# A change to a kernel

A Trainium2 kernel in raw Bass for eight cores. Each change is traced through the code before it is run; then its result is given, and at the end why.

## The inputs

From the reference program:

~~~python
D_MODEL = 1024
BATCH = 8
SEQ = 2048
DEPTH = 4
DEC_BATCH = 128
DEC_SEQ = 4
PAST_LEN = 16384
PAGE_SIZE = 128
N_MIXERS = 2
N_CONV = (DEPTH + 1) // 2
N_POOL = DEPTH // 2
CONV_W = 3
POOL_WINDOWS = (2, 4, 8, 16)
N_POOL_GROUPS = len(POOL_WINDOWS)
POOL_GROUP = D_MODEL // N_POOL_GROUPS
POOL_HIST = max(POOL_WINDOWS) - 1
D_FF = 2816
N_NORMS = 6
EPS = 1e-6
kernel_name = "macaron_conv_pool_hybrid_step"
def setup_inputs(seed: int = 0) -> dict:
    key = jax.random.key(seed)
    ks = jax.random.split(key, 14)
    f32 = jnp.float32
    nrm = lambda k, shape, sc: jax.random.normal(k, shape, f32) * sc
    return {
        "x_prompt": nrm(ks[0], (BATCH, SEQ, D_MODEL), 1.0),
        "x_sample": nrm(ks[1], (DEC_BATCH, DEC_SEQ, D_MODEL), 1.0),
        "state_conv": nrm(ks[2], (N_CONV, DEC_BATCH, CONV_W - 1, D_MODEL), 1.0),
        "state_pool": nrm(ks[3], (N_POOL, DEC_BATCH, POOL_HIST, D_MODEL), 1.0),
        "norm_gains": 1.0 + nrm(ks[4], (DEPTH, N_NORMS, D_MODEL), 0.1),
        "ffn_w_gate": nrm(ks[5], (DEPTH, 2, D_MODEL, D_FF), D_MODEL ** -0.5),
        "ffn_w_up": nrm(ks[6], (DEPTH, 2, D_MODEL, D_FF), D_MODEL ** -0.5),
        "ffn_w_down": nrm(ks[7], (DEPTH, 2, D_FF, D_MODEL), D_FF ** -0.5),
        "conv_w_in": nrm(ks[8], (N_CONV, D_MODEL, 3 * D_MODEL), D_MODEL ** -0.5),
        "conv_kernel": nrm(ks[9], (N_CONV, CONV_W, D_MODEL), CONV_W ** -0.5),
        "conv_w_out": nrm(ks[10], (N_CONV, D_MODEL, D_MODEL), D_MODEL ** -0.5),
        "pool_w_group": nrm(ks[11], (N_POOL, N_POOL_GROUPS, POOL_GROUP, POOL_GROUP), POOL_GROUP ** -0.5),
        "pool_scale": 1.0 + nrm(ks[12], (N_POOL, D_MODEL), 0.1),
    }
~~~

## The kernel

This version passes the check below. Parts that the changes do not touch are left out, as marked.

~~~python
import collections
import numpy as np
import concourse.bass as bass
import concourse.mybir as mybir
from concourse.bass_utils import run_bass_kernel_spmd
F32 = mybir.dt.float32
BF16 = mybir.dt.bfloat16
AF = mybir.ActivationFunctionType
ALU = mybir.AluOpType
D = 1024
DFF = 2816
NCH = 8
NFC = 22
SEQ = 2048
NSQ = 16
NSM = NSQ * 4
NTOK = SEQ + NSM
TS = 424
NT = 5
LAST = NT - 1
NPL = SEQ - LAST * TS
HIST = 15
SW = NSQ * 19
NGU = 8
NDN = 8
GUW = 2048
DNW = 1024
SLOTW = GUW + DNW
GMAX = 6
NBIG = 7
NRS = 3
EPS = 1e-6
N_CORES = 8
N_LAYERS = 4
N_SLOTS = 4 * 44 + 2 * 11 + 2 * 1
TW = NCH * TS
TABLE_NS = 1283.0
LOAD_NS = 11000.0
def mm_ns(w):
    return 2.4 + w / 2.4
def dve_ns(n):
    return 160.0 + n / 0.96
def act_ns(n):
    return 172.0 + n / 1.2
def pool_ns(n):
    return 154.0 + 2.27 * n
class Prog:
    def __init__(self, nc):
        self.nc = nc
        self.eng = {}
        for name in ("pe", "act", "dve", "pool", "sp"):
            self.eng[name] = dict(sem=nc.alloc_semaphore("s_" + name), count=0, waited={}, ops=[])
# ... lines 53 to 55 left out
        self.final_tokens = {}
        self.free = {n: 0.0 for n in self.eng}
        self.est_w = collections.defaultdict(float)
        self.est_r = collections.defaultdict(float)
        self.est_q = collections.defaultdict(float)
        self.table = "silu"
    def dma_sem(self, name):
        s = self.nc.alloc_semaphore(name)
        self.dma_cnt[s.num] = 0
        return s
    def ready(self, reads, writes):
        t = 0.0
        for r in reads:
            t = max(t, self.est_w[r])
        for w in writes:
            t = max(t, self.est_w[w], self.est_r[w])
        return t
    def op(self, eng, fn, reads=(), writes=(), cost=500.0, dma_sem=None, final=False, table=None, queue=None):
        e = self.eng[eng]
        deps = {}
        def add(tok):
            if tok is None:
                return
            k = tok[0].num
            if k not in deps or deps[k][1] < tok[1]:
                deps[k] = tok
        for r in reads:
            add(self.lastw.get(r))
        for w in writes:
            add(self.lastw.get(w))
            for tok in self.readers.get(w, {}).values():
                add(tok)
        waits = []
        for k, (sem, val) in deps.items():
            if eng == "pe" and sem is e["sem"]:
                continue
            if e["waited"].get(k, 0) >= val:
                continue
            e["waited"][k] = val
            waits.append((sem, val))
        if dma_sem is not None:
            self.dma_cnt[dma_sem.num] += 16
            tok = (dma_sem, self.dma_cnt[dma_sem.num])
            inc = (dma_sem, 16)
        else:
            e["count"] += 1
            tok = (e["sem"], e["count"])
            inc = (e["sem"], 1)
        e["ops"].append((waits, fn, inc))
        start = max(self.free[eng], self.ready(reads, writes))
        if table is not None and table != self.table:
            self.table = table
            start = max(self.free[eng] + TABLE_NS, start)
        if dma_sem is not None:
            self.free[eng] = start + 60.0
        else:
            self.free[eng] = start + cost
        if eng == "pool" and dma_sem is None and cost > 600.0:
            self.free["dve"] = max(self.free["dve"], start) + 0.55 * cost
        end = start + cost + 60.0
        if queue is not None:
            begin = max(start, self.est_q[queue])
            self.est_q[queue] = begin + cost
            end = begin + cost + 2500.0
        for r in reads:
            self.readers.setdefault(r, {})[tok[0].num] = tok
            self.est_r[r] = max(self.est_r[r], end)
        for w in writes:
            self.lastw[w] = tok
            self.readers[w] = {}
            self.est_w[w] = end
            self.est_r[w] = 0.0
        if final:
            self.final_tokens[tok[0].num] = tok
        return tok
    def emit(self):
        nc = self.nc
        finals = list(self.final_tokens.values())
        class FirstWait:
            def __init__(self, h):
                self._h = h
                self._pend = None
            def __getattr__(self, name):
                attr = getattr(self._h, name)
                if not callable(attr):
                    return attr
                def g(*a, **k):
                    ins = attr(*a, **k)
                    if self._pend is not None and hasattr(ins, "_wait_ge"):
                        s_, v_ = self._pend
                        self._pend = None
                        ins._wait_ge(s_, v_)
                    return ins
                return g
        def replay(name, h):
            px = FirstWait(h)
            for waits, fn, inc in self.eng[name]["ops"]:
                for s, v in waits[:-1]:
                    h.wait_ge(s, v)
                px._pend = waits[-1] if waits else None
                ins = fn(px)
                assert px._pend is None
                ins.then_inc(inc[0], inc[1])
        with nc.Block() as block:
            @block.tensor
            def _(h):
                replay("pe", h)
            @block.scalar
            def _(h):
                replay("act", h)
            @block.vector
            def _(h):
                replay("dve", h)
            @block.gpsimd
            def _(h):
                replay("pool", h)
            @block.sync
            def _(h):
                replay("sp", h)
                for s, v in finals:
                    h.wait_ge(s, v)
class Chain:
    def __init__(self):
        self.items = collections.deque()
    def op(self, eng, fn, reads=(), writes=(), **kw):
        self.items.append(("ops", [(eng, fn, list(reads), list(writes), kw)]))
    def group(self, ops):
        self.items.append(("ops", ops))
    def mark(self, m):
        self.items.append(("mark", m))
    def need(self, m):
        self.items.append(("need", m))
    def call(self, fn):
        self.items.append(("call", fn))
    def take(self, box):
        self.items.append(("take", box))
class Sched:
    SLACK = {"pe": 0.0, "act": 1200.0, "dve": 3000.0, "pool": 3000.0, "sp": 4000.0}
    AHEAD = {"pe": -300.0, "act": 1500.0, "dve": 1500.0, "pool": 1500.0, "sp": 6000.0}
    def __init__(self, P):
        self.P = P
        self.chains = []
        self.done = set()
        self.floor = 0.0
        self.free_slots = None
    def now(self):
        return max(self.P.free["pe"], self.floor)
    def step(self, ch, forced):
        P = self.P
# ... lines 205 to 223 left out
        return True
    def pump(self):
        for ch in self.chains:
            while ch.items and self.step(ch, False):
                pass
        self.chains = [c for c in self.chains if c.items]
    def force(self):
        for ch in self.chains:
            if not ch.items:
                continue
            kind, what = ch.items[0]
            if (kind == "need" and what not in self.done) or (kind == "take" and not self.free_slots):
                continue
            self.floor = max(self.floor, self.start_of(ch))
            assert self.step(ch, True)
            self.pump()
            return
        assert False, [c.items[0] for c in self.chains if c.items]
    def require(self, marker):
        self.pump()
        while marker not in self.done:
            self.force()
    def flush(self):
        self.pump()
        while self.chains:
            self.force()
def build_program():
    nc = bass.Bass("TRN2", target_bir_lowering=False)
    P = Prog(nc)
    S = Sched(P)
    x_in = nc.dram_tensor("x_in", [NT, 128, TW], F32, kind="ExternalInput").ap()
    sconv = nc.dram_tensor("sconv", [2, 128, NCH * NSQ * 2], F32, kind="ExternalInput").ap()
    spool = nc.dram_tensor("spool", [2, 128, NCH * SW], F32, kind="ExternalInput").ap()
    sold = nc.dram_tensor("sold", [2, NSQ, HIST, D], F32, kind="ExternalInput").ap()
    wstream = nc.dram_tensor("wstream", [N_SLOTS, 128, SLOTW], F32, kind="ExternalInput").ap()
    params_d = nc.dram_tensor("params", [128, 256], F32, kind="ExternalInput").ap()
    y_o = nc.dram_tensor("y_o", [NT, 128, TW], F32, kind="ExternalOutput").ap()
    cs_p = nc.dram_tensor("cs_p", [2, 128, NCH * 2], F32, kind="ExternalOutput").ap()
    cs_s = nc.dram_tensor("cs_s", [2, 128, NCH * NSQ * 2], F32, kind="ExternalOutput").ap()
    ps_p = nc.dram_tensor("ps_p", [2, 128, NCH * HIST], F32, kind="ExternalOutput").ap()
    ps_n = nc.dram_tensor("ps_n", [2, 128, NCH * NSM], F32, kind="ExternalOutput").ap()
    ps_old = nc.dram_tensor("ps_old", [2, NSQ, HIST - 4, D], F32, kind="ExternalOutput").ap()
    xd = nc.dram_tensor("xd", [NT, 128, TW], F32, kind="Internal").ap()
    hT = nc.alloc_sbuf_tensor("hT", [128, NT, NCH, TS], BF16)
    acc = nc.alloc_sbuf_tensor("acc", [128, NBIG, TW], F32)
    accb = acc.bitcast(BF16).reshape([128, NBIG, 2, NCH, TS])
    acc4 = acc.reshape([128, NBIG, NCH, TS])
    ringg = nc.alloc_sbuf_tensor("ringg", [128, NGU, GUW], BF16)
    ringd = nc.alloc_sbuf_tensor("ringd", [128, NDN, DNW], BF16)
    gt = nc.alloc_sbuf_tensor("gt", [128, 2, GMAX, TS], BF16)
    sa = nc.alloc_sbuf_tensor("sa", [128, 2, TS], F32)
    rs = nc.alloc_sbuf_tensor("rs", [128, NRS, TS], F32)
    ssum = nc.alloc_sbuf_tensor("ssum", [128, 2, TS], F32)
    params = nc.alloc_sbuf_tensor("params_sb", [128, 256], F32)
    ones_bf = nc.alloc_sbuf_tensor("ones_bf", [128, 128], BF16)
    epst = nc.alloc_sbuf_tensor("epst", [128, 2], F32)
    ZW = 2 + NPL + NSQ * 6
    zfw = nc.alloc_sbuf_tensor("zf", [128, 2 * ZW], F32)
    zf = [zfw[:, i * ZW:(i + 1) * ZW] for i in range(2)]
    tbw = nc.alloc_sbuf_tensor("tbw", [128, 1024], F32)
    tb = tbw[:, 0:2 * TS].rearrange("p (i k) -> p i k", i=2)
    pw = tbw.bitcast(BF16)
    zc = nc.alloc_sbuf_tensor("zc", [128, NCH, 2], F32)
    poolh = nc.alloc_sbuf_tensor("poolh", [128, NCH, HIST], F32)
    samp = nc.alloc_sbuf_tensor("samp", [128, NCH * NSM], F32)
    psamp = samp[:, :].rearrange("p (c k) -> p c k", c=NCH)
    csamp = samp[:, 0:NCH * NSQ * 2].rearrange("p (c k) -> p c k", c=NCH)
    chist = samp[:, NCH * NSQ * 2:2 * NCH * NSQ * 2].rearrange("p (c k) -> p c k", c=NCH)
    invc = nc.alloc_sbuf_tensor("invc", [128, 4, 16], F32)
    tmpf = nc.alloc_sbuf_tensor("tmpf", [128, 2, 16], F32)
    psa = [nc.alloc_psum_tensor(f"psa{i}", [128, 512], F32) for i in range(4)]
    pso = [nc.alloc_psum_tensor(f"pso{i}", [128, 512], F32) for i in range(3)]
    pss = nc.alloc_psum_tensor("pss", [128, 512], F32)
    gu_sem = [P.dma_sem(f"gu{i}") for i in range(NGU)]
    dn_sem = [P.dma_sem(f"dn{i}") for i in range(NDN)]
    xl_sem = [P.dma_sem(f"xl{i}") for i in range(NBIG)]
    xst_sem = [P.dma_sem(f"xst{i}") for i in range(NBIG)]
    us_sem = [P.dma_sem(f"us{i}") for i in range(2)]
    misc_sem = P.dma_sem("misc")
    yl_sem = [P.dma_sem(f"yl{i}") for i in range(4)]
    misc2_sem = P.dma_sem("misc2")
    chist_sem = P.dma_sem("chist")
    csp_sem = P.dma_sem("csp")
    css_sem = P.dma_sem("css")
    psp_sem = P.dma_sem("psp")
    psn_sem = P.dma_sem("psn")
    h2h_sem = P.dma_sem("h2h")
    pw_sem = P.dma_sem("pw")
    cnt = {"psa": 0, "pso": 0, "q": 0, "chain": 0}
    def next_psa():
        i = cnt["psa"] % 4
        cnt["psa"] += 1
        return i
    def next_pso():
        i = cnt["pso"] % 3
        cnt["pso"] += 1
        return i
    SUBS = []
    for l in range(N_LAYERS):
        SUBS.append(("ffn", l, 0))
        SUBS.append(("conv" if l % 2 == 0 else "pool", l, 0))
        SUBS.append(("ffn", l, 1))
    HALVES = [tuple(range((NT + 1) // 2)), tuple(range((NT + 1) // 2, NT))]
    LATE = [tuple(range(NT // 2)), tuple(range(NT // 2, NT))]
    sets_of = [LATE if l % 2 and s_ else HALVES for kind, l, s_ in SUBS]
    wbase = []
    base = []
    order = []
    b_ = 0
    for si, (kind, l, s_) in enumerate(SUBS):
        wbase.append(b_)
        base.append(len(order))
        n = {"ffn": NFC, "conv": 11, "pool": 1}[kind]
        if kind != "pool":
            for _ in HALVES:
# ... lines 339 to 341 left out
    class Ring:
        def __init__(self, name, buf, n, lo, hi, sems, cost):
            self.name, self.buf, self.n, self.lo, self.hi, self.sems, self.cost = name, buf, n, lo, hi, sems, cost
            self.issued = 0
            self.rel = set()
            self.ptr = 0
        def issue_one(self, after=()):
            i = self.issued
            s = i % self.n
            P.op("pool", lambda g: g.dma_start(out=self.buf[:, s, :], in_=wstream[order[i], :, self.lo:self.hi]),
                 reads=list(after), writes=[(self.name, s)], dma_sem=self.sems[s], cost=self.cost, queue="sw")
            self.issued += 1
        def can(self):
            return self.issued < min(self.ptr + self.n, len(order))
        def release(self, idxs):
            self.rel.update(idxs)
            while self.ptr in self.rel:
                self.rel.discard(self.ptr)
                self.ptr += 1
            fill()
        def key(self, idx):
            return (self.name, idx % self.n)
    GU = Ring("gu", ringg, NGU, 0, GUW, gu_sem, 3600.0)
    DN = Ring("dn", ringd, NDN, GUW, SLOTW, dn_sem, 1800.0)
    def fill(after=()):
        while True:
            if GU.can() and (GU.issued <= DN.issued or not DN.can()):
                GU.issue_one(after)
            elif DN.can():
                DN.issue_one(after)
            else:
                return
    def wcols(idx, off, n=128):
        if off < GUW:
            return ringg[:, idx % NGU, off:off + n]
        return ringd[:, idx % NDN, off - GUW:off - GUW + n]
    acc_free = collections.deque(range(NBIG))
    S.free_slots = acc_free
    acc_n = {"freed": 0}
    def acc_take():
        if not acc_free:
            S.require(("accfree", acc_n["freed"]))
        return acc_free.popleft()
    def acc_give(a):
        acc_free.append(a)
        S.done.add(("accfree", acc_n["freed"]))
        acc_n["freed"] += 1
    def akeys(a, lo=0, hi=TW):
        return [("acc", a, c) for c in range(lo // TS, (hi - 1) // TS + 1)]
    def hkeys(t, cs=range(NCH)):
        return [("h", c, t) for c in cs]
    def okeys(box, cs=range(NCH)):
        return [("of", box, c) for c in cs]
    def gcol(l, n, c):
        return (l * 6 + n) * 8 + c
    def v4(ap):
        return ap.rearrange("p (s k) -> p s k", k=4)
    def npr_of(t):
        return TS if t < LAST else NPL
    def wid(t):
        return TS if t < LAST else NPL + NSM
    P.op("sp", lambda h: h.dma_start(out=params[:], in_=params_d), writes=[("params",)], dma_sem=misc_sem, cost=3000.0)
    P.op("dve", lambda v: v.memset(ones_bf[:], 1.0), writes=[("ones",)], cost=100.0)
    P.op("dve", lambda v: v.memset(epst[:, 0:1], EPS), writes=[("eps",)], cost=100.0)
    P.op("dve", lambda v: v.memset(epst[:, 1:2], 4.0 * EPS), writes=[("eps",)], cost=100.0)
    for g in range(4):
        w = 2 << g
        P.op("dve", lambda v, g=g, w=w: v.memset(invc[:, g, :], 1.0 / w), writes=[("invc", g)], cost=100.0)
        for i in range(min(w - 1, HIST)):
            P.op("dve", lambda v, g=g, i=i: v.memset(invc[:, g, i:i + 1], 1.0 / (i + 1)), writes=[("invc", g)], cost=100.0)
    amap = {}
    def ch_square(ch, src_fn, skeys_fn, t, fine=False):
        w = wid(t)
        if fine:
            for i in range(4):
                cs = range(i * 2, i * 2 + 2)
                ch.op("act", lambda a, i=i: a.activation(out=hT[:, t, i * 2:i * 2 + 2, 0:w], in_=src_fn(i), func=AF.Square),
                      reads=skeys_fn(cs), writes=hkeys(t, cs), cost=act_ns(2 * w))
            return
        for half in range(2):
            cs = range(half * 4, half * 4 + 4)
            ch.op("act", lambda a, half=half: a.activation(out=hT[:, t, half * 4:half * 4 + 4, 0:w], in_=src_fn(half), func=AF.Square),
                  reads=skeys_fn(cs), writes=hkeys(t, cs), cost=act_ns(4 * w))
    def ch_stats(ch, t, s, half):
        w = wid(t)
        hv = [hT[:, t, 2 * i:2 * i + 2, 0:w] for i in range(4)]
        sv = ssum[:, :, 0:w]
        kw = dict(cost=dve_ns(2 * w))
        ch.group([
            ("dve", lambda v: v.tensor_tensor(out=sv, in0=hv[0], in1=hv[1], op=ALU.add), hkeys(t), [("ssum",)], kw),
            ("dve", lambda v: v.tensor_tensor(out=sv, in0=sv, in1=hv[2], op=ALU.add), hkeys(t, (4, 5)) + [("ssum",)], [("ssum",)], kw),
            ("dve", lambda v: v.tensor_tensor(out=hv[0], in0=sv, in1=hv[3], op=ALU.add), hkeys(t, (6, 7)) + [("ssum",)], hkeys(t, (0, 1)), kw),
        ])
        def f(pe):
            for c in range(2):
                mm = pe.matmul(pss[:, 0:w], lhsT=ones_bf[:], rhs=hT[:, t, c, 0:w], start=(c == 0), stop=(c == 1))
            return mm
        sc = (4.0 if half else 1.0) / D
        ei = 1 if half else 0
        ch.group([
            ("pe", f, hkeys(t, (0, 1)) + [("ones",)], [("pss",)], dict(cost=2 * mm_ns(w))),
            ("act", lambda a: a.activation(out=pss[:, 0:w], in_=pss[:, 0:w], func=AF.Ln, scale=sc, bias=epst[:, ei:ei + 1]),
             [("pss",), ("eps",)], [("pss",)], dict(cost=act_ns(w) + 65.0, table="lnexp")),
            ("act", lambda a: a.activation(out=rs[:, s, 0:w], in_=pss[:, 0:w], func=AF.Exp, scale=-0.5),
             [("pss",)], [("rs", s)], dict(cost=act_ns(w), table="lnexp")),
        ])
    def ch_post(ch, l, n, t, s, A, X, half, keep=False):
        w = wid(t)
        ch_square(ch, lambda hf: acc4[:, A["a"], hf * 4:hf * 4 + 4, 0:w], lambda cs: okeys(A, cs), t)
        ch_stats(ch, t, s, half)
        for hf in range(2):
            for c in range(hf * 4, hf * 4 + 4):
                gc_ = gcol(l, n, c)
                ch.op("dve", lambda v, c=c, gc_=gc_: v.scalar_tensor_tensor(
                    out=acc4[:, A["a"], c, 0:w], in0=acc4[:, A["a"], c, 0:w], scalar=params[:, gc_:gc_ + 1], in1=rs[:, s, 0:w],
                    op0=ALU.mult, op1=ALU.mult),
                    reads=[("of", A, c), ("rs", s), ("params",)], writes=[("of", A, c)], cost=dve_ns(w) + 40.0)
            cs = range(hf * 4, hf * 4 + 4)
            eng = "dve"
            ch.op(eng, lambda g_, hf=hf: g_.tensor_tensor(
                out=acc4[:, X["a"], hf * 4:hf * 4 + 4, 0:w], in0=acc4[:, X["a"], hf * 4:hf * 4 + 4, 0:w],
                in1=acc4[:, A["a"], hf * 4:hf * 4 + 4, 0:w], op=ALU.add),
                reads=okeys(X, cs) + okeys(A, cs), writes=okeys(X, cs), cost=dve_ns(4 * w) if eng == "dve" else pool_ns(4 * w))
        if not keep:
            ch.call(lambda: acc_give(A["a"]))
    def ch_last(ch, l, n, t, s, A, X):
        w = wid(t)
        ch_square(ch, lambda i: acc4[:, A["a"], i * 2:i * 2 + 2, 0:w], lambda cs: okeys(A, cs), t, True)
        ch_stats(ch, t, s, True)
        for i in range(4):
            cs = range(i * 2, i * 2 + 2)
            for c in cs:
                gc_ = gcol(l, n, c)
                ch.op("dve", lambda v, c=c, gc_=gc_: v.scalar_tensor_tensor(
                    out=acc4[:, A["a"], c, 0:w], in0=acc4[:, A["a"], c, 0:w], scalar=params[:, gc_:gc_ + 1], in1=rs[:, s, 0:w],
                    op0=ALU.mult, op1=ALU.mult),
                    reads=[("of", A, c), ("rs", s), ("params",)], writes=[("of", A, c)], cost=dve_ns(w) + 40.0)
            ch.op("dve", lambda v, i=i: v.tensor_tensor(
                out=acc4[:, X["a"], i * 2:i * 2 + 2, 0:w], in0=acc4[:, X["a"], i * 2:i * 2 + 2, 0:w],
                in1=acc4[:, A["a"], i * 2:i * 2 + 2, 0:w], op=ALU.add),
                reads=okeys(X, cs) + okeys(A, cs), writes=okeys(X, cs), cost=dve_ns(2 * w))
            ch.op("sp", lambda h, i=i: h.dma_start(out=y_o[t, :, i * 2 * TS:(i * 2 + 2) * TS].rearrange("p (c k) -> p c k", c=2),
                                                   in_=acc4[:, X["a"], i * 2:i * 2 + 2, :]),
                  reads=okeys(X, cs), dma_sem=yl_sem[i], final=True, cost=5000.0)
    def ch_load(ch, t, src, after=None):
        X = {}
        ch.take(X)
        if src is x_in and t == 0 and after is None:
            for i, sem in enumerate((misc2_sem, None)):
                cs = range(i * 4, i * 4 + 4)
                ch.op("sp", lambda h, i=i: h.dma_start(
                    out=acc4[:, X["a"], i * 4:i * 4 + 4, :], in_=x_in[t, :, i * 4 * TS:(i + 1) * 4 * TS].rearrange("p (c k) -> p c k", c=4)),
                    writes=okeys(X, cs), dma_sem=sem or (lambda: xl_sem[X["a"]]), cost=5000.0 + 4500.0 * i)
            return X
        if after:
            ch.op("sp", lambda h: h.dma_start(out=acc4[:, X["a"], :, :], in_=src[t].rearrange("p (c k) -> p c k", c=NCH)),
                  reads=okeys(after), writes=okeys(X), dma_sem=lambda: xl_sem[X["a"]], cost=13000.0)
            return X
        ch.op("sp", lambda h: h.dma_start(out=acc4[:, X["a"], :, :], in_=src[t].rearrange("p (c k) -> p c k", c=NCH)),
              reads=[("xd", t)] if src is xd else [], writes=okeys(X), dma_sem=lambda: xl_sem[X["a"]], cost=LOAD_NS)
        return X
    def ch_store(ch, t, X, dst):
        ch.op("sp", lambda h: h.dma_start(out=dst[t].rearrange("p (c k) -> p c k", c=NCH), in_=acc4[:, X["a"], :, :]),
              reads=okeys(X), writes=[("xd", t)], dma_sem=lambda: xst_sem[X["a"]], final=dst is y_o, cost=10000.0)
    def ch_pre(ch, l, n, t, s, X):
        w = wid(t)
        ch_square(ch, lambda hf: acc4[:, X["a"], hf * 4:hf * 4 + 4, 0:w], lambda cs: okeys(X, cs), t)
        ch_stats(ch, t, s, False)
        for c in range(NCH):
            gc_ = gcol(l, n, c)
            ch.op("dve", lambda v, c=c, gc_=gc_: v.scalar_tensor_tensor(
                out=hT[:, t, c, 0:w], in0=acc4[:, X["a"], c, 0:w], scalar=params[:, gc_:gc_ + 1], in1=rs[:, s, 0:w],
                op0=ALU.mult, op1=ALU.mult),
                reads=[("of", X, c), ("rs", s), ("params",)], writes=[("h", c, t)], cost=dve_ns(w) + 40.0)
        ch.call(lambda: acc_give(X["a"]))
    def ch_pool(ch, l, si, t, s, A, X):
        j = l // 2
        npr = npr_of(t)
        W = HIST + npr
        UW = 2 * W
        smp = t == LAST
        U = [0, UW] if not smp else [0, 0]
        a_of = lambda: A["a"]
        A0 = 2 * UW if not smp else UW
        AW = 2 * max(W, SW)
        H = [A0 + AW, A0 + AW + 2 * SW]
        acf = lambda lo, n: acc[:, a_of(), lo:lo + n]
        pair = lambda lo, w_: acf(lo, 2 * w_).rearrange("p (i k) -> p i k", k=w_)
        zfl = lambda n, w_: zfw[:, 0:n].rearrange("p (i k) -> p i k", k=w_)
        aw = lambda lo, hi: [("of", A, c) for c in range(lo // TS, (hi - 1) // TS + 1)]
        uk = lambda i: ("pu", t, i)
        ak = ("pa", t)
# ... lines 534 to 539 left out
        if smp:
            for g in range(2):
                ch.op("sp", lambda h, g=g: h.dma_start(out=acf(H[g], 2 * SW), in_=spool[j, :, g * 2 * SW:(g + 1) * 2 * SW]),
                      writes=[hk(g)] + aw(H[g], H[g] + 2 * SW), dma_sem=us_sem[g], cost=3000.0)
        def windows(src, srck, dst2, tot, w, wn):
            sh = 1
            i = 0
            while sh < w:
                dst, dk = dst2[i % 2]
                lo = 2 * sh - 1
                ch.op("pool", lambda g_, dst=dst, src=src, lo=lo, sh=sh, tot=tot: g_.tensor_tensor(
                    out=dst()[:, :, lo:tot], in0=src()[:, :, lo:tot], in1=src()[:, :, lo - sh:tot - sh], op=ALU.add),
                    reads=srck, writes=dk, cost=pool_ns(2 * tot))
                src, srck = dst, dk
                sh *= 2
                i += 1
            return src, srck
        for g in range(4):
            w = 2 << g
# ... lines 559 to 574 left out
            WA = lambda: pair(A0, W)
            WB = lambda: zfl(UW, W)
# ... lines 577 to 623 left out
        for dc in range(NCH):
            g, dsub = dc // 2, dc % 2
            box = {}
            def fp(pe, g=g, dsub=dsub, box=box):
                for cc in range(2):
                    o_ = (g * 2 + cc) * 256 + dsub * 128
                    mm = pe.matmul(pso[box["io"]][:, 0:wid(t)], lhsT=pw[:, o_:o_ + 128], rhs=hT[:, t, 2 * g + cc, 0:wid(t)],
                                   start=(cc == 0), stop=(cc == 1))
                return mm
            sc = 240 + j * 8 + dc
            ch.items.append(("pool_out", (box, fp, g, dc, sc, t, a_of, wsk_all)))
        if smp:
            ch.op("sp", lambda h: h.dma_start(out=ps_n[j], in_=samp[:, :]),
                  reads=[("samp",), ("chist",)], dma_sem=psn_sem, final=True, cost=3000.0)
            ch.op("sp", lambda h: h.dma_start(out=ps_p[j], in_=poolh[:].rearrange("p c k -> p (c k)")),
                  reads=[("poolh", g) for g in range(4)], dma_sem=psp_sem, final=True, cost=3000.0)
    def resolve(keys):
        out = []
        for k in keys:
            out.append(("acc", k[1]["a"], k[2]) if k[0] == "of" else k)
        return out
    def lazy(kw):
        d = kw.get("dma_sem")
        return dict(kw, dma_sem=d()) if callable(d) else kw
    def start_of(ch):
        kind, what = ch.items[0]
        if kind != "ops":
            return 0.0
        eng, fn, reads, writes, kw = what[0]
        return max(P.ready(resolve(reads), resolve(writes)), P.free[eng]) - S.AHEAD[eng]
    S.start_of = start_of
    step0 = S.step
    def step(ch, forced):
        kind, what = ch.items[0]
        if kind == "take":
            if not acc_free:
                return False
            what["a"] = acc_free.popleft()
            ch.items.popleft()
            return True
        if kind == "pool_out":
            box, fp, g, dc, sc, t, a_of, wsk_all = what
            io = cnt["pso"] % 3
            reads = hkeys(t, (2 * g, 2 * g + 1)) + [("pw",)]
            if not forced:
                if P.ready(reads, [("pso", io)]) > S.now() - 300.0 or P.free["act"] > S.now() + 900.0:
                    return False
            box["io"] = next_pso()
            P.op("pe", fp, reads=reads, writes=[("pso", io)], cost=2 * mm_ns(wid(t)))
            a = a_of()
            P.op("act", lambda e, io=io, dc=dc, sc=sc, a=a: e.activation(out=acc4[:, a, dc, 0:wid(t)], in_=pso[io][:, 0:wid(t)], func=AF.Copy, scale=params[:, sc:sc + 1]),
                 reads=[("pso", io), ("params",)], writes=[("acc", a, dc)] + wsk_all, cost=act_ns(wid(t)) + 30.0)
            ch.items.popleft()
            return True
        if kind == "ops":
            ch.items[0] = ("ops", [(e_, f_, resolve(r_), resolve(w_), lazy(k_)) for e_, f_, r_, w_, k_ in what])
            ok = step0(ch, forced)
            if not ok:
                ch.items[0] = ("ops", what)
            return ok
        return step0(ch, forced)
    S.step = step
    first_x = {}
    def make_chain(si, t):
        kind, l, s_ = SUBS[si] if si >= 0 else (None, 0, 0)
        ch = Chain()
        k = cnt["chain"]
        cnt["chain"] += 1
        s = k % NRS
        if k >= NRS:
            ch.need(("chain", k - NRS))
        if si < 0:
            X = ch_load(ch, t, x_in, first_x.get(t - 1))
            first_x[t] = X
            nxt = SUBS[0]
        else:
            A = {}
            ch.need(("fin", si, t))
            ch.call(lambda: A.update(a=amap.pop(t)))
            if k >= 2:
                ch.need(("x", k - 2))
            X = ch_load(ch, t, xd if si else x_in, {})
            nxt = SUBS[si + 1] if si + 1 < len(SUBS) else None
            n = 3 if kind == "conv" else (1 if s_ == 0 else 5)
            if nxt is not None and nxt[0] == "pool":
                ch_post(ch, l, n, t, s, A, X, True, keep=True)
                ch_store(ch, t, X, xd)
                ch_square(ch, lambda hf, X=X: acc4[:, X["a"], hf * 4:hf * 4 + 4, 0:wid(t)], lambda cs, X=X: okeys(X, cs), t)
                ch_stats(ch, t, s, False)
                ch_pool(ch, l, si + 1, t, s, A, X)
                ch.mark(("x", k))
                X = ch_load(ch, t, xd)
                ch_post(ch, l, 3, t, s, A, X, False)
                si += 1
                nxt = SUBS[si + 1]
            elif nxt is None and t == LAST:
                ch_last(ch, l, n, t, s, A, X)
            else:
                ch_post(ch, l, n, t, s, A, X, kind == "ffn")
            if nxt is not None or t < LAST:
                ch_store(ch, t, X, xd if nxt is not None else y_o)
        if nxt is not None:
            nk, nl, ns = nxt
            ch_pre(ch, nl, 2 if nk == "conv" else (0 if ns == 0 else 4), t, s, X)
            ch.mark(("h", si + 1, t))
        ch.mark(("x", k))
        ch.mark(("chain", k))
        S.chains.append(ch)
    outs = collections.deque()
    def run_outs(n):
        for _ in range(min(n, len(outs))):
            outs.popleft()()
            S.pump()
    def slot_ready(idx, both=False):
        while GU.issued <= idx or (both and DN.issued <= idx):
            assert outs, ("slot not loaded", idx)
            run_outs(1)
    def ffn(si):
        kind, l, s_ = SUBS[si]
        units = []
        for k, ts in enumerate(sets_of[si]):
            groups = [6, 5, 6, 5]
            if si == 0 and k == 0:
                groups = [2, 4, 5, 6, 5]
            if si == len(SUBS) - 1 and k == 1:
                groups = [6, 6, 3, 4, 3]
            assert sum(groups) == NFC and max(groups) <= GMAX
            ng = len(groups)
            gs = [sum(groups[0:i]) for i in range(ng)]
            seq = [(gi, t) for gi in range(ng) for t in ts]
            if si == len(SUBS) - 1 and k == 1:
                p, q = ng - 2, ng - 1
                seq[-6:] = [(p, ts[0]), (p, ts[1]), (q, ts[0]), (q, ts[1]), (p, ts[2]), (q, ts[2])]
            units += [(base[si] + k * NFC + gs[gi], groups[gi], gi == 0, gi == ng - 1, t, t == ts[-1]) for gi, t in seq]
        if si + 1 < len(SUBS) and SUBS[si + 1][0] == "pool":
            P.op("pool", lambda g: g.dma_start(out=pw[:], in_=wstream[wbase[si + 1], :, 0:2048]), writes=[("pw",), ("tb", 0), ("tb", 1)], dma_sem=pw_sem, cost=8000.0)
        for t in range(NT):
            make_chain(si, t)
        for ui, (b0, G, opens, ends, t, closes) in enumerate(units):
            u = ui % 2
            w = wid(t)
            if opens:
                S.require(("h", si, t))
            for jj in range(G):
                idx = b0 + jj
                slot_ready(idx)
                q = cnt["q"] % 2
                cnt["q"] += 1
                ia, ib = next_psa(), next_psa()
                def fa(pe, s, i, off, t=t, w=w):
                    for k in range(NCH):
                        mm = pe.matmul(psa[i][:, 0:w], lhsT=wcols(s, off + k * 128),
                                       rhs=hT[:, t, k, 0:w], start=(k == 0), stop=(k == NCH - 1))
                    return mm
                P.op("pe", lambda pe, fa=fa, s=idx, ia=ia: fa(pe, s, ia, 0), reads=hkeys(t) + [GU.key(idx)], writes=[("psa", ia)], cost=8 * mm_ns(w))
                P.op("pe", lambda pe, fa=fa, s=idx, ib=ib: fa(pe, s, ib, 1024), reads=hkeys(t) + [GU.key(idx)], writes=[("psa", ib)], cost=8 * mm_ns(w))
                P.op("act", lambda a, ia=ia, q=q, w=w: a.activation(out=sa[:, q, 0:w], in_=psa[ia][:, 0:w], func=AF.Silu),
                     reads=[("psa", ia)], writes=[("sa", q)], cost=act_ns(w), table="silu")
# ... lines 782 to 784 left out
                if closes:
                    GU.release([idx])
                S.pump()
                run_outs(-(-len(outs) // max(1, G - 2 - jj)))
            slots = [b0 + jj for jj in range(G)]
            for c in range(NCH):
                def out(c=c, opens=opens, ends=ends, t=t, u=u, G=G, slots=slots, closes=closes, w=w):
                    if opens and c == 0:
                        amap[t] = acc_take()
                    a = amap[t]
                    io = next_pso()
                    assert DN.issued > slots[-1]
                    def fo(pe):
                        for jj in range(G):
                            mm = pe.matmul(pso[io][:, 0:w], lhsT=wcols(slots[jj], GUW + c * 128),
                                           rhs=gt[:, u, jj, 0:w], start=(jj == 0), stop=(jj == G - 1))
                        return mm
                    P.op("pe", fo, reads=[("g", u, jj) for jj in range(G)] + [DN.key(s) for s in slots], writes=[("pso", io)], cost=G * mm_ns(w))
                    if opens:
                        P.op("act", lambda e: e.activation(out=acc4[:, a, c, 0:w], in_=pso[io][:, 0:w], func=AF.Copy),
                             reads=[("pso", io)], writes=[("acc", a, c)], cost=act_ns(w))
                    else:
                        P.op("dve", lambda v: v.tensor_tensor(out=acc4[:, a, c, 0:w], in0=pso[io][:, 0:w], in1=acc4[:, a, c, 0:w], op=ALU.add),
                             reads=[("pso", io), ("acc", a, c)], writes=[("acc", a, c)], cost=dve_ns(w))
                    if c == NCH - 1:
                        if closes:
                            DN.release(slots)
                        if ends:
                            S.done.add(("fin", si, t))
                outs.append(out)
    def conv(si):
        kind, l, s_ = SUBS[si]
        j = l // 2
        for t in range(NT):
            make_chain(si, t)
        kcol = lambda k, c: 192 + (j * 3 + k) * 8 + c
        P.op("sp", lambda h: h.dma_start(out=samp[:, NCH * NSQ * 2:2 * NCH * NSQ * 2], in_=sconv[j]), writes=[("chist",)], dma_sem=chist_sem, cost=3000.0)
        P.op("dve", lambda v: v.memset(zc[:], 0.0), writes=[("zc", c) for c in range(NCH)], cost=100.0)
        zn = 0
        for hi, ts in enumerate(HALVES):
            b0 = base[si] + hi * 11
            bslot = {}
            def b2(c, t):
                return accb[:, bslot[t], (t - ts[0]) % 2, c, 0:wid(t)]
            def b2key(c, t):
                return ("acc", bslot[t], ((t - ts[0]) % 2) * 4 + c // 2)
# ... lines 831 to 844 left out
                P.op("sp", lambda h: h.dma_start(out=cs_s[j], in_=samp[:, 0:NCH * NSQ * 2]), reads=[("samp",)], dma_sem=css_sem, final=True, cost=3000.0)
                P.op("sp", lambda h: h.dma_start(out=cs_p[j], in_=zc[:].rearrange("p c k -> p (c k)")), reads=[("zc", c) for c in range(NCH)], dma_sem=csp_sem, final=True, cost=3000.0)
            slot_ready(b0 + 10, True)
            wslots = [b0 + 8 + i for i in range(3)]
            for t in ts:
# ... lines 850 to 852 left out
                for dc in range(NCH):
                    io = next_pso()
                    def fw(pe, dc=dc, io=io, w=w, bs=[b2(cc, t) for cc in range(NCH)], wslots=wslots):
                        for cc in range(NCH):
                            mm = pe.matmul(pso[io][:, 0:w], lhsT=wcols(wslots[cc // 3], (cc % 3) * 1024 + dc * 128),
                                           rhs=bs[cc], start=(cc == 0), stop=(cc == NCH - 1))
                        return mm
# ... lines 860 to 870 left out
    def conv_step(j, c, t, s, zi, bb, bk, kcol, also):
# ... lines 872 to 875 left out
        zs = z[:, 2 + NPL:ZW].rearrange("p (s k) -> p s k", k=6)
        if not smp:
            z = zfw[:, zi * ZW:zi * ZW + 2 + TS]
        zk = ("zf", zi)
        tk = ("tb", zi)
# ... lines 881 to 886 left out
        for bank, bkey, off in ((psa[ic], ("psa", ic), 1024), (psa[iv], ("psa", iv), 2048), (pso[io], ("pso", io), 0)):
            def fm(pe, bank=bank, off=off):
                for k in range(NCH):
                    mm = pe.matmul(bank[:, 0:w], lhsT=wcols(s, off + k * 128), rhs=hT[:, t, k, 0:w],
                                   start=(k == 0), stop=(k == NCH - 1))
                return mm
            P.op("pe", fm, reads=hkeys(t) + [(DN if off == 2048 else GU).key(s)], writes=[bkey], cost=8 * mm_ns(w))
        q = cnt["q"] % 2
        cnt["q"] += 1
# ... lines 896 to 910 left out
        if smp:
            P.op("pool", lambda g_: g_.tensor_copy(out=csamp[:, c, :].rearrange("p (s k) -> p s k", k=2), in_=zs[:, :, 4:6]),
                 reads=[zk], writes=[("samp",)], cost=240.0)
        for kk, off in ((k1, 1), (k2, 2)):
            P.op("dve", lambda v, kk=kk, off=off: v.scalar_tensor_tensor(
                out=tb[:, zi, 0:npr], in0=z[:, off:off + npr], scalar=params[:, kk:kk + 1], in1=tb[:, zi, 0:npr],
                op0=ALU.mult, op1=ALU.add),
                reads=[zk, tk, ("params",)], writes=[tk], cost=dve_ns(npr))
            if smp:
                P.op("dve", lambda v, kk=kk, off=off: v.scalar_tensor_tensor(
                    out=v4(tb[:, zi, NPL:w]), in0=zs[:, :, off:off + 4], scalar=params[:, kk:kk + 1], in1=v4(tb[:, zi, NPL:w]),
                    op0=ALU.mult, op1=ALU.add),
                    reads=[zk, tk, ("params",)], writes=[tk], cost=200.0)
        P.op("dve", lambda v: v.tensor_tensor(out=bb, in0=pso[io][:, 0:w], in1=tb[:, zi, 0:w], op=ALU.mult),
             reads=[("pso", io), tk], writes=[bk], cost=dve_ns(w))
    for t in range(NT):
        make_chain(-1, t)
    S.pump()
    GU.issue_one([("acc", 0, 0)])
    fill([("acc", 0, c) for c in range(NCH)])
    for si, (kind, l, s_) in enumerate(SUBS):
        if si == 1:
            for j in range(2):
                P.op("sp", lambda h, j=j: h.dma_start(out=ps_old[j], in_=sold[j, :, 4:HIST, :]), dma_sem=h2h_sem, final=True, cost=3000.0)
        if kind == "conv":
            conv(si)
        elif kind == "ffn":
            ffn(si)
    run_outs(len(outs))
    S.flush()
    P.emit()
    return nc
def _kblock(w):
    return w.reshape(8, 128, w.shape[1]).transpose(1, 0, 2).reshape(128, 8 * w.shape[1])
def build_wstream(ffn_w_gate, ffn_w_up, ffn_w_down, conv_w_in, conv_w_out, pool_w_group):
    ws = np.zeros((N_SLOTS, 128, SLOTW), np.float32)
    i = 0
    for l in range(4):
        for s in range(2):
            if s == 1:
                j = l // 2
                if l % 2 == 0:
                    for c in range(8):
                        for part in range(3):
                            ws[i, :, part * 1024:(part + 1) * 1024] = _kblock(conv_w_in[j][:, part * 1024 + c * 128:part * 1024 + (c + 1) * 128])
                        i += 1
                    wo = conv_w_out[j].reshape(8, 128, 1024).transpose(1, 0, 2).reshape(128, 8192)
                    ws[i, :, :] = wo[:, 0:3072]
                    ws[i + 1, :, :] = wo[:, 3072:6144]
                    ws[i + 2, :, 0:2048] = wo[:, 6144:8192]
                    i += 3
                else:
                    ws[i, :, 0:2048] = pool_w_group[j].reshape(4, 2, 128, 256).transpose(2, 0, 1, 3).reshape(128, 2048)
                    i += 1
            for jf in range(NFC):
# ... lines 966 to 971 left out
def build_params(norm_gains, conv_kernel, pool_scale):
    pr = np.zeros((128, 256), np.float32)
    pr[:, 0:192] = norm_gains.reshape(24, 8, 128).transpose(2, 0, 1).reshape(128, 192)
    pr[:, 192:240] = conv_kernel.reshape(6, 8, 128).transpose(2, 0, 1).reshape(128, 48)
    pr[:, 240:256] = pool_scale.reshape(2, 8, 128).transpose(2, 0, 1).reshape(128, 16)
    return pr
_NC_CACHE = {}
def kernel(x_prompt, x_sample, state_conv, state_pool, norm_gains, ffn_w_gate, ffn_w_up, ffn_w_down,
# ... lines 980 to 992 left out
        sp = np.zeros((2, 128, NCH, NSQ, 19), np.float32)
# ... lines 994 to 1001 left out
    R = res.results
# ... lines 1003 to 1021 left out
~~~

## The check

Each version is built for the chip and then run in the instruction-level simulator with its race detector on. The run must end, and the outputs must be finite and agree with the reference within bounds. A version can fail by a data race, a semaphore race, a deadlock, NaN or inf, wrong values, a read of memory that it has not written, or a refusal by the build. The simulator fills memory that was never written with NaN and refuses most reads of bytes that still belong to an earlier tile.

## Change 1, to the kernel above

~~~diff
--- before.py
+++ after.py
@@ -27,6 +27,7 @@
 DNW = 1024
 SLOTW = GUW + DNW
 GMAX = 6
+WARM = 28
 NBIG = 7
 NRS = 3
 EPS = 1e-6
@@ -301,7 +302,7 @@
     us_sem = [P.dma_sem(f"us{i}") for i in range(2)]
     misc_sem = P.dma_sem("misc")
     yl_sem = [P.dma_sem(f"yl{i}") for i in range(4)]
-    misc2_sem = P.dma_sem("misc2")
+    xq_sem = [P.dma_sem(f"xq{i}") for i in range(4)]
     chist_sem = P.dma_sem("chist")
     csp_sem = P.dma_sem("csp")
     css_sem = P.dma_sem("css")
@@ -402,6 +403,7 @@
         return TS if t < LAST else NPL + NSM
     P.op("sp", lambda h: h.dma_start(out=params[:], in_=params_d), writes=[("params",)], dma_sem=misc_sem, cost=3000.0)
     P.op("dve", lambda v: v.memset(ones_bf[:], 1.0), writes=[("ones",)], cost=100.0)
+    P.op("dve", lambda v: v.memset(ssum[:, :, :], 0.0), writes=[("ssum",)], cost=900.0)
     P.op("dve", lambda v: v.memset(epst[:, 0:1], EPS), writes=[("eps",)], cost=100.0)
     P.op("dve", lambda v: v.memset(epst[:, 1:2], 4.0 * EPS), writes=[("eps",)], cost=100.0)
     for g in range(4):
@@ -486,16 +488,12 @@
     def ch_load(ch, t, src, after=None):
         X = {}
         ch.take(X)
-        if src is x_in and t == 0 and after is None:
-            for i, sem in enumerate((misc2_sem, None)):
-                cs = range(i * 4, i * 4 + 4)
+        if src is x_in and after is not None:
+            for i in range(4):
+                cs = range(i * 2, i * 2 + 2)
                 ch.op("sp", lambda h, i=i: h.dma_start(
-                    out=acc4[:, X["a"], i * 4:i * 4 + 4, :], in_=x_in[t, :, i * 4 * TS:(i + 1) * 4 * TS].rearrange("p (c k) -> p c k", c=4)),
-                    writes=okeys(X, cs), dma_sem=sem or (lambda: xl_sem[X["a"]]), cost=5000.0 + 4500.0 * i)
-            return X
-        if after:
-            ch.op("sp", lambda h: h.dma_start(out=acc4[:, X["a"], :, :], in_=src[t].rearrange("p (c k) -> p c k", c=NCH)),
-                  reads=okeys(after), writes=okeys(X), dma_sem=lambda: xl_sem[X["a"]], cost=13000.0)
+                    out=acc4[:, X["a"], i * 2:i * 2 + 2, :], in_=x_in[t, :, i * 2 * TS:(i * 2 + 2) * TS].rearrange("p (c k) -> p c k", c=2)),
+                    reads=after, writes=okeys(X, cs), dma_sem=xq_sem[i], cost=4000.0 + 2000.0 * i + (4000.0 if t else 0.0))
             return X
         ch.op("sp", lambda h: h.dma_start(out=acc4[:, X["a"], :, :], in_=src[t].rearrange("p (c k) -> p c k", c=NCH)),
               reads=[("xd", t)] if src is xd else [], writes=okeys(X), dma_sem=lambda: xl_sem[X["a"]], cost=LOAD_NS)
@@ -503,9 +501,10 @@
     def ch_store(ch, t, X, dst):
         ch.op("sp", lambda h: h.dma_start(out=dst[t].rearrange("p (c k) -> p c k", c=NCH), in_=acc4[:, X["a"], :, :]),
               reads=okeys(X), writes=[("xd", t)], dma_sem=lambda: xst_sem[X["a"]], final=dst is y_o, cost=10000.0)
-    def ch_pre(ch, l, n, t, s, X):
+    def ch_pre(ch, l, n, t, s, X, fine=False):
         w = wid(t)
-        ch_square(ch, lambda hf: acc4[:, X["a"], hf * 4:hf * 4 + 4, 0:w], lambda cs: okeys(X, cs), t)
+        m = 2 if fine else 4
+        ch_square(ch, lambda i: acc4[:, X["a"], i * m:i * m + m, 0:w], lambda cs: okeys(X, cs), t, fine)
         ch_stats(ch, t, s, False)
         for c in range(NCH):
             gc_ = gcol(l, n, c)
@@ -683,7 +682,7 @@
             return ok
         return step0(ch, forced)
     S.step = step
-    first_x = {}
+    FIRST = [[], [("gu", 0)], [("gu", 2)], [("gu", 4)], [("gu", 6)]]
     def make_chain(si, t):
         kind, l, s_ = SUBS[si] if si >= 0 else (None, 0, 0)
         ch = Chain()
@@ -693,8 +692,7 @@
         if k >= NRS:
             ch.need(("chain", k - NRS))
         if si < 0:
-            X = ch_load(ch, t, x_in, first_x.get(t - 1))
-            first_x[t] = X
+            X = ch_load(ch, t, x_in, FIRST[t])
             nxt = SUBS[0]
         else:
             A = {}
@@ -724,7 +722,7 @@
                 ch_store(ch, t, X, xd if nxt is not None else y_o)
         if nxt is not None:
             nk, nl, ns = nxt
-            ch_pre(ch, nl, 2 if nk == "conv" else (0 if ns == 0 else 4), t, s, X)
+            ch_pre(ch, nl, 2 if nk == "conv" else (0 if ns == 0 else 4), t, s, X, si < 0 and t == 0)
             ch.mark(("h", si + 1, t))
         ch.mark(("x", k))
         ch.mark(("chain", k))
@@ -744,13 +742,15 @@
         for k, ts in enumerate(sets_of[si]):
             groups = [6, 5, 6, 5]
             if si == 0 and k == 0:
-                groups = [2, 4, 5, 6, 5]
+                groups = [2, 2, 3, 4, 6, 5]
             if si == len(SUBS) - 1 and k == 1:
                 groups = [6, 6, 3, 4, 3]
             assert sum(groups) == NFC and max(groups) <= GMAX
             ng = len(groups)
             gs = [sum(groups[0:i]) for i in range(ng)]
             seq = [(gi, t) for gi in range(ng) for t in ts]
+            if si == 0 and k == 0:
+                seq[0:6] = [(0, 0), (1, 0), (0, 1), (1, 1), (0, 2), (1, 2)]
             if si == len(SUBS) - 1 and k == 1:
                 p, q = ng - 2, ng - 1
                 seq[-6:] = [(p, ts[0]), (p, ts[1]), (q, ts[0]), (q, ts[1]), (p, ts[2]), (q, ts[2])]
@@ -763,6 +763,9 @@
             u = ui % 2
             w = wid(t)
             if opens:
+                S.pump()
+                while outs and (("h", si, t) not in S.done or P.ready(hkeys(t), []) > P.free["pe"]):
+                    run_outs(1)
                 S.require(("h", si, t))
             for jj in range(G):
                 idx = b0 + jj
@@ -923,11 +926,23 @@
                     reads=[zk, tk, ("params",)], writes=[tk], cost=200.0)
         P.op("dve", lambda v: v.tensor_tensor(out=bb, in0=pso[io][:, 0:w], in1=tb[:, zi, 0:w], op=ALU.mult),
              reads=[("pso", io), tk], writes=[bk], cost=dve_ns(w))
-    for t in range(NT):
+    warm = ssum.bitcast(BF16).reshape([128, 4 * TS])
+    def warm_up(pe):
+        for _ in range(WARM):
+            mm = pe.matmul(pss[:, 0:TS], lhsT=ones_bf[:], rhs=warm[:, 0:TS], start=True, stop=True)
+        return mm
+    P.op("pe", warm_up, reads=[("ones",), ("ssum",)], writes=[("pss",)], cost=WARM * 2 * mm_ns(TS))
+    make_chain(-1, 0)
+    S.pump()
+    GU.issue_one([("acc", 0, 2)])
+    GU.issue_one([("acc", 0, 6)])
+    GU.issue_one()
+    for i in range(3):
+        DN.issue_one()
+    fill()
+    for t in range(1, NT):
         make_chain(-1, t)
     S.pump()
-    GU.issue_one([("acc", 0, 0)])
-    fill([("acc", 0, c) for c in range(NCH)])
     for si, (kind, l, s_) in enumerate(SUBS):
         if si == 1:
             for j in range(2):
~~~

### Trace

1. The diff, hunk by hunk.
 - `WARM = 28` is a new constant.
 - `misc2_sem` goes; `xq_sem[0..3]` arrives.
 - DVE memset of all of `ssum`, key `("ssum",)`.
 - `ch_load`: the half split and the `okeys(after)` path go. A four-quarter load on `xq_sem[i]` runs for `src is x_in and after is not None`.
 - `ch_pre` takes `fine`; the square then covers two chunks at a time.
 - `FIRST` gives each initial tile a list of `("gu", n)` keys.
 - Sublayer 0, first half: groups `[2, 2, 3, 4, 6, 5]`, with `seq[0:6]` reordered.
 - At `opens`, pending `outs` drain while the h tile is late.
 - PE warm-up into `pss`; weight issues reordered around `make_chain(-1, 0)`.

2. Semaphore count. One removed, four added, a net of three. Listed allocations are 5 engine semaphores, 16 ring, 14 for xl/xst, 2 us, 4 yl and about ten single ones. That is under the 256 on the core, of which some are reserved.

3. Memset and warm-up. `ssum` is [128, 2, 424] F32, 3392 bytes per partition, which is 1696 BF16 = `4 * TS`. `ssum.bitcast(BF16).reshape([128, 4 * TS])` therefore matches. `warm[:, 0:TS]` reads 424 BF16 zeros, written by the new memset before the op that lists `("ssum",)` in `reads`. `ones_bf` is written earlier. Both tokens are on the DVE semaphore, so `add` keeps the larger one and the first matmul carries it. The output is 424 fp32 = 1696 bytes, inside one bank. Each matmul has `start=True`, so nothing stale accumulates. The statistics matmul in `pss` is on PE, whose matmuls complete in program order, and Ln waits for it. The first real write of `ssum` by DVE waits on the PE reader token. Closed.

4. Fine square. With `fine`, m = 2 and `src_fn(i)` yields chunks 2i and 2i+1. `ch_square` calls it for i = 0..3 with `cs = range(i*2, i*2+2)`. The key sets match the quarter loads. Only t = 0 of the initial chains uses it. Closed.

5. Does `after` reach other callers? For `si >= 0` the call is `ch_load(ch, t, xd if si else x_in, {})`. At si = 0, `{}` is not None, so those five loads also take the quarter path. `Chain.op` does `list(reads)`, which is `[]` for the dict. `okeys(X, cs)` covers chunks 0-7 over i = 0..3, and the DRAM slice `i*2*TS:(i*2+2)*TS` is the matching quarter. The data are right. These loads add five more increments to each `xq_sem[i]`. The `xd` loads after the pool sublayer pass no `after` and use `xl_sem`.

6. Groups. 2+2+3+4+6+5 = 22, max 6. The start indices are 0, 2, 4, 7, 11, 17. The first six units are (0,t0),(1,t0),(0,t1),(1,t1),(0,t2),(1,t2). `opens` is true for gi 0 and comes before gi 1 of each t, so `amap[t]` exists before the add. Group 0 closes at unit 4 and group 1 at unit 5. The ring then has ptr 4 and 12 issued. Group 3 needs index 10, which is present. Group 4 needs index 16, so ptr must be at least 9; group 3 has released 7-10, giving ptr 11. The DN ring follows through the outs: group 0's last outs run in unit 5, and group 3's run inside group 4's first unit. The assertion `DN.issued > slots[-1]` holds at each.

7. `gt` double buffering. u alternates 0, 1. For G = 2, jj = 0 the divisor is `max(1, 0)` = 1, so all pending outs run before unit ui+1 ends. Buffer u is thus read before unit ui+2 writes it. The new `while outs` loop only drains earlier and ends when outs are empty; `S.require` then forces as before.

8. Can the gu keys deadlock SP and Pool? Every wait made by `Prog.op` names a token of an op emitted earlier, and every engine replays in emission order. Even if `("gu", 4)` had been refilled before the t = 3 load is emitted, its refill precedes the load in that total order. No cycle can form.

9. What guards `xq_sem`? Count its values: t = 0 raises `xq_sem[0]` to 16, t = 1 to 32, t = 2 to 48, and so on. ACT's first fine square waits for `xq_sem[0] >= 16`. Question: is t = 1's quarter 0 issued only after t = 0's quarter 0 has landed? The t = 1 load has `reads=[("gu", 0)]` and writes a fresh acc slot, so SP waits only for `gu_sem[0] >= 16`. Pool issued gu slot 0 under `GU.issue_one([("acc", 0, 2)])`. Chunk 2 belongs to quarter 1, so Pool waited for `xq_sem[1] >= 16`. Nothing there waits on `xq_sem[0]`, nor on `xq_sem[2]` or `[3]`.

10. Does SP queue order supply the missing edge? The Trainium skill's DMA page says HWDGE completion is not FIFO per issuing engine, and that two DMAs in flight on one semaphore let one's early engine completions fill the other's count. So order on SP does not close step 9. For `xq_sem[0]` the value 16 can be reached by part of t = 0's quarter 0 plus part of t = 1's.

11. Middle trip, t = 1 against t = 2. The t = 2 load waits for `("gu", 2)`. Pool issues that slot after waiting for chunks 2 and 6 of acc 0, which gives `xq_sem[1] >= 16` and `xq_sem[3] >= 16`. Neither says anything of t = 1's quarters, which need 32. The t = 1 squares wait for `xq_sem[i] >= 32` while t = 2's increments towards 48 may be in flight. All four semaphores are exposed here.

12. Last initial trips. Chains 3 and 4 carry `need(("chain", 0))` and `need(("chain", 1))`, but these are emission-time marks and give SP no hardware wait. Only acc slot reuse or a refilled gu slot adds one, and neither covers the preceding tile's quarters.

13. Which waits went with the removed block? The old load had `reads=okeys(after)`, so SP waited for the whole previous tile before the next one, and each tile used `xl_sem[X["a"]]`, one semaphore per slot; tile 0's first half had `misc2_sem` to itself. Both protections are gone for `x_in`. `h2h_sem` also carries two unordered DMAs, but its only wait is for the final total 32, which one outcome alone meets. That case differs from the intermediate waits of 16, 32 and 48.

14. Weighing. Warm-up, group order, rings and shapes close. The standing fault is that `xq_sem[i]` is shared by tiles whose DMAs nothing orders, with intermediate thresholds waited on. Data can be read early only as a result of this, so the semaphore fault is met first. Whether the detector treats one SP queue's completions as ordered is not shown, which leaves real room for a pass. The forecast is a semaphore race on `xq_sem` during the first tile loads.

Verdict before the run: it fails with a semaphore race (chance of passing: 30 in 100).

### Result

The version failed with a semaphore race.

~~~text
SemaphoreRace: SP (I-36017) increments semaphore 144:xq2 from 16 to 32 and is not ordered after Activation (I-24935)'s wait for it >= 16, which can be met by SP (I-36013) (incremented it to 16) and also by this update: on hardware the wait may pass after either.
~~~

## Trying a fix

Steps 9 and 10: `xq2` is `xq_sem[2]`; I-36013 is tile 0's quarter 2, I-36017 tile 1's, unordered with Activation's wait for 16. Each acc slot needs its own four semaphores, also covering step 5's loads, because slot reuse already waits for the earlier tile's readers.

~~~diff
--- before.py
+++ after.py
@@ -303,5 +303,5 @@
     misc_sem = P.dma_sem("misc")
     yl_sem = [P.dma_sem(f"yl{i}") for i in range(4)]
-    xq_sem = [P.dma_sem(f"xq{i}") for i in range(4)]
+    xq_sem = [P.dma_sem(f"xq{i}") for i in range(4 * NBIG)]
     chist_sem = P.dma_sem("chist")
     csp_sem = P.dma_sem("csp")
@@ -494,5 +494,5 @@
                 ch.op("sp", lambda h, i=i: h.dma_start(
                     out=acc4[:, X["a"], i * 2:i * 2 + 2, :], in_=x_in[t, :, i * 2 * TS:(i * 2 + 2) * TS].rearrange("p (c k) -> p c k", c=2)),
-                    reads=after, writes=okeys(X, cs), dma_sem=xq_sem[i], cost=4000.0 + 2000.0 * i + (4000.0 if t else 0.0))
+                    reads=after, writes=okeys(X, cs), dma_sem=lambda i=i: xq_sem[4 * X["a"] + i], cost=4000.0 + 2000.0 * i + (4000.0 if t else 0.0))
             return X
         ch.op("sp", lambda h: h.dma_start(out=acc4[:, X["a"], :, :], in_=src[t].rearrange("p (c k) -> p c k", c=NCH)),
~~~

A second load on one semaphore now refills the same acc slot, so SP waits for tokens that follow the first load's landing and its readers. Pool's later waits through the `gu` reader tokens count increments that precede that refill. The 24 extra semaphores keep the listed total below the 256 on the core, of which some are reserved. The remaining risks are reserved semaphore numbers and a second fault hidden in the left-out lines; both look small. Chance of passing: 88 in 100.

The patched version passed the check.

The pass confirms that semaphores per acc slot and quarter cure the fault; a chip run was not made. The quarter loads, `FIRST` keys and warm-up stay; the patch spends 24 more semaphores. It covers sublayer 0's reloads too, which no run tested alone. "Each acc slot needs its own four semaphores" overstates: ordering each next increment after the counted ones would also do. No other printed place needs mending.

## Why change 1 failed

An increment is safe if it is ordered after the wait or after the increments which that wait counted. Here it is ordered after neither: SP's only edge comes through `("gu", 0)` from a chunk of quarter 1. The completion rule is the one that step 10 takes from the Trainium skill's DMA page. Before the change the initial loads had separate semaphores. A chip could be harmed: the square could read a quarter that has not fully landed (not run).

The trace in hindsight. The forecast was right, by the right cause. Steps 9 and 10 decided it.

Step 13 is false: "so SP waited for the whole previous tile before the next one". `first_x[t]` holds a dictionary that only the take item fills. All five `make_chain(-1, t)` calls ran before `S.pump()`, so `if after:` saw an empty dictionary and the plain load was used, without those reads. Separate semaphores alone protected the initial loads of the passing kernel.

Step 12 is also false where it says "Only acc slot reuse or a refilled gu slot adds one": `FIRST` gives tiles 3 and 4 the keys `("gu", 4)` and `("gu", 6)`, and even the first fill of such a slot makes SP wait on its `gu_sem`. Like the key of tile 2, those fills do not wait for the preceding tile's quarters.

The result settles step 14's doubt about whether the detector objects. It does not settle the exposure claimed for `xq_sem[0]` and `xq_sem[3]`, nor the tile 1 against tile 2 pairs. Step 10's last sentence, on tile 0 against tile 1 for `xq_sem[0]`, is doubtful: by the Trainium skill's DMA page an increment lands only after every earlier write of its engine, and each of these 128-partition loads runs on all 16 engines. The full count on `xq_sem[1]`, which the edge through `("gu", 0)` includes, then implies that the earlier quarter 0 has landed, but it says nothing of the later quarters 2 and 3. The patched version removes all of those pairs among the initial tiles, since each of them loads a different acc slot.

To carry over. When a change moves loads of several tiles onto one shared set of DMA semaphores, check for each intermediate threshold that the next increment on that semaphore is ordered after the wait for it, or after the increments which that wait counts, and check which quarter the ordering key really covers.
